# A change to a kernel

A Trainium2 kernel in Tile. Each change is traced through the code before it is run; then its result is given, and at the end why.

## The inputs

From the reference program:

~~~python
D_MODEL = 1024
BATCH = 1
SEQ = 2048
DEPTH = 2
N_EVEN = (DEPTH + 1) // 2
N_ODD = DEPTH // 2
NORM_EPS = 1e-6
RG_WIDTH = D_MODEL
RG_HEADS = 8
RG_HEAD_DIM = RG_WIDTH // RG_HEADS
RG_CONV = 4
RG_C = 8.0
RG_CONV_LEFT = 2
SC_WIDTH = D_MODEL
SC_CONV = 3
SC_CONV_LEFT = 1
EVEN_IN = 2 * RG_WIDTH + 4 * SC_WIDTH
EVEN_MIX = RG_WIDTH + SC_WIDTH
GLA_HEADS = 4
GLA_KEY = D_MODEL // 2
GLA_VAL = D_MODEL
GLA_DK = GLA_KEY // GLA_HEADS
GLA_DV = GLA_VAL // GLA_HEADS
GLA_RANK = 16
GLA_NORMALIZER = 16.0
GLA_CHUNK = 64
ODD_IN = 2 * GLA_KEY + 2 * GLA_VAL + 2 * GLA_RANK
kernel_name = 'hybrid_rglru_shortconv_gla_encoder'
_drawn_inputs = setup_inputs
def setup_inputs(seed: int = 0) -> dict:
    key = jax.random.key(seed)
    ks = jax.random.split(key, 20)
    nrm = jax.random.normal
    f32 = jnp.float32
    lam_a = jax.random.uniform(ks[8], (N_EVEN, 2, RG_WIDTH), f32, minval=0.9, maxval=0.999)
    lam_s = lam_a ** (1.0 / RG_C)
    rg_lambda = jnp.log(lam_s) - jnp.log1p(-lam_s)
    return {
        'x': nrm(ks[0], (BATCH, SEQ, D_MODEL), f32),
        'even_norm_pre': 1.0 + 0.05 * nrm(ks[1], (N_EVEN, D_MODEL), f32),
        'even_norm_post': 1.0 + 0.05 * nrm(ks[2], (N_EVEN, D_MODEL), f32),
        'even_w_in': nrm(ks[3], (N_EVEN, D_MODEL, EVEN_IN), f32) * D_MODEL ** -0.5,
        'rg_conv_w': nrm(ks[4], (N_EVEN, RG_CONV, RG_WIDTH), f32) * RG_CONV ** -0.5,
        'rg_conv_b': 0.01 * nrm(ks[5], (N_EVEN, RG_WIDTH), f32),
        'rg_gate_w': nrm(ks[6], (N_EVEN, 2, 2, RG_HEADS, RG_HEAD_DIM, RG_HEAD_DIM), f32) * RG_HEAD_DIM ** -0.5,
        'rg_gate_b': 0.01 * nrm(ks[7], (N_EVEN, 2, 2, RG_HEADS, RG_HEAD_DIM), f32),
        'rg_lambda': rg_lambda,
        'sc_conv_w': nrm(ks[9], (N_EVEN, SC_CONV, SC_WIDTH), f32) * SC_CONV ** -0.5,
        'even_w_out': nrm(ks[10], (N_EVEN, EVEN_MIX, D_MODEL), f32) * EVEN_MIX ** -0.5,
        'odd_norm_pre': 1.0 + 0.05 * nrm(ks[11], (N_ODD, D_MODEL), f32),
        'odd_norm_post': 1.0 + 0.05 * nrm(ks[12], (N_ODD, D_MODEL), f32),
        'odd_w_in': nrm(ks[13], (N_ODD, D_MODEL, ODD_IN), f32) * D_MODEL ** -0.5,
        'gla_w_gate_lr': nrm(ks[14], (N_ODD, 2, GLA_RANK, GLA_KEY), f32) * GLA_RANK ** -0.5,
        'gla_b_gate': 1.0 + 0.3 * nrm(ks[15], (N_ODD, 2, GLA_KEY), f32),
        'gla_norm_g': 1.0 + 0.05 * nrm(ks[16], (N_ODD, GLA_DV), f32),
        'odd_w_out': nrm(ks[17], (N_ODD, GLA_VAL, D_MODEL), f32) * GLA_VAL ** -0.5,
    }
def setup_inputs(seed=0):
    import zlib
    import numpy as np
    out = dict(_drawn_inputs(seed))
    spreads = {}
    factors = {'rg_gate_b': 8.0}
    for name, (base, spread) in spreads.items():
        noise = np.random.default_rng([zlib.crc32(name.encode()), seed]).standard_normal(out[name].shape)
        drawn = base * np.exp(spread * noise) if base else spread * noise
        out[name] = __import__('jax').numpy.asarray(drawn.astype(out[name].dtype))
    for name, factor in factors.items():
        out[name] = (out[name] * factor).astype(out[name].dtype)
    return out
~~~

## The kernel

This version passes the check below. Parts that the changes do not touch are left out, as marked.

~~~python
from contextlib import ExitStack
import concourse.bass as bass
import concourse.tile as tile
from concourse import mybir
from concourse._compat import with_exitstack
F32 = mybir.dt.float32
F16 = mybir.dt.float16
F32R = mybir.dt.float32r
I32 = mybir.dt.int32
U8 = mybir.dt.uint8
AF = mybir.ActivationFunctionType
ALU = mybir.AluOpType
PSUM = bass.MemoryType.PSUM
DRAM = bass.MemoryType.DRAM
T = 2048
D = 1024
NCH = 4
CH = 512
NSLOT = 23
EPS = 1e-6
C_GPRE, C_GPOST, C_CW, C_CB, C_GB, C_LAM, C_SW = 0, 8, 16, 48, 56, 88, 104
C_OPRE, C_OPOST, C_BG, C_HG, NPAR = 128, 136, 144, 152, 154
SETS = {
# ... lines 24 to 29 left out
HOME = {AF.Exp: 0, AF.Tanh: 2, AF.Sigmoid: 2, AF.Sqrt: 3, AF.Ln: 6, AF.Silu: 18}
class Ev:
    __slots__ = ("t",)
    def __init__(self):
        self.t = None
class Thread:
    __slots__ = ("gen", "prio", "ready", "req")
class Order:
    def __init__(self):
        self.free = {"P": 0.0, "A": 0.0, "V": 0.0, "G": 0.0, "D": 0.0}
        self.table = None
        self.logs = False
        self.load = None
        self.threads = []
        self.cur = None
        self.pools = {}
    def lacks(self, r):
        return len(r) > 2 and r[2] in HOME and (self.table is None or r[2] not in SETS[self.table][1])
    def pool(self, name, n, caps=None):
        self.pools[name] = dict(free=[(0.0, i) for i in range(n)], caps=dict(caps or {}), used={})
    def put(self, name, ident, role=None, t=None):
        p = self.pools[name]
        p["free"].append((self.cur.ready if t is None else t, ident))
        if role is not None:
            p["used"][role] -= 1
    def spawn(self, gen, prio=5):
        th = Thread()
        th.gen, th.prio, th.req = gen, prio, None
        th.ready = self.cur.ready if self.cur is not None else 0.0
        self.threads.append(th)
        self.threads.sort(key=lambda x: x.prio)
        outer = self.cur
        self.step(th, None)
        self.cur = outer
    def step(self, th, val):
        self.cur = th
        try:
            th.req = th.gen.send(val)
        except StopIteration:
            th.req = None
            if th in self.threads:
                self.threads.remove(th)
# ... lines 72 to 95 left out
    def run(self):
        while True:
            self.settle()
            if not self.threads:
                return
            best = None
            for th in self.threads:
# ... lines 103 to 118 left out
            if e == "A" and self.lacks(th.req):
                self.table = 6 if self.logs and th.req[2] == AF.Exp else HOME[th.req[2]]
                self.load(SETS[self.table][0])
            self.free[e] = st + cost
# ... lines 123 to 125 left out
def trunk_kernel(ctx: ExitStack, tc: tile.TileContext, xT, w_in, gate_w, w_out, odd_w, lr_w, lr_gw, odd_wo, params, outT):
    nc = tc.nc
    ctx.enter_context(tc.manual_schedule())
    S = Order()
    S.load = nc.scalar.preload_act_table_set
    cpool = ctx.enter_context(tc.tile_pool(name="cst", bufs=1))
    slots = ctx.enter_context(tc.tile_pool(name="slots", bufs=1))
    wpool = ctx.enter_context(tc.tile_pool(name="wts", bufs=1))
    pspool = ctx.enter_context(tc.tile_pool(name="psum", bufs=1, space=PSUM))
    drams = ctx.enter_context(tc.tile_pool(name="spill", bufs=1, space=DRAM))
# ... lines 136 to 138 left out
    S.pool("slot", NSLOT, dict(
        XC=4, TMP=4, H=8, XA=1, UA=1, UH=1, R=2, I=2, T=2, A=2, G=1, U=1, YH=1, GW=1, W4=1, Z0=2,
        WO=8, YC=6, YB=2, XR=2, H2=8, LM=1, V=3, WX=2, QS=2, E=4, SB=1, O=2, YL=1, TP=1,
        WO2=4, YC2=4, ZB=2, ZX=2))
    uid = [0]
    def nm(p):
        uid[0] += 1
        return f"{p}_{uid[0]}"
    class Slot:
        __slots__ = ("id", "role", "t")
    def get(role, shape, dt=F32):
        i = yield ("get", "slot", role)
        s = Slot()
        s.id, s.role = i, role
        s.t = slots.tile(shape, dt, tag=f"s{i}", name=nm(role))
        return s
    def put(s):
        S.put("slot", s.id, s.role)
    def bank(cls, shape=(128, 512)):
        i = yield ("get", "ps", cls)
        s = Slot()
        s.id, s.role = i, cls
        s.t = pspool.tile(list(shape), F32, tag=f"p{i}", name=nm("ps"))
        return s
    def unbank(s):
        S.put("ps", s.id, s.role)
    def wget(kind, shape, dt):
        i = yield ("get", kind, kind)
        s = Slot()
        s.id, s.role = i, kind
        s.t = wpool.tile(shape, dt, tag=f"{kind}{i}", name=nm(kind))
        return s
    def wput(s):
        S.put(s.role, s.id, s.role)
    def nfree(ap):
        n = 1
        for d in ap.shape[1:]:
            n *= d
        return n
    def act(out, in_, func, scale=1.0, bias=None, accum=None):
        n = nfree(in_)
        c = 0.18 + n * 0.00087
        if not isinstance(scale, float):
            c += 0.09
        kw = {}
        if bias is not None:
            kw["bias"] = bias
            c += 0.09
        if accum is not None:
            kw["accum_out"] = accum
            c += 0.2
        yield ("A", c, func)
        nc.scalar.activation(out=out, in_=in_, func=func, scale=scale, **kw)
    def stt(out, in0, scalar, in1, op0, op1):
        yield ("V", 0.06 + nfree(in0) * 0.00111)
        nc.vector.scalar_tensor_tensor(out=out, in0=in0, scalar=scalar, in1=in1, op0=op0, op1=op1)
    def tt(out, in0, in1, op):
        yield ("V", 0.06 + nfree(out) * 0.00111)
        nc.vector.tensor_tensor(out=out, in0=in0, in1=in1, op=op)
    def ts(out, in0, s1, s2, op0, op1=None, fast=True):
        yield ("V", 0.06 + nfree(in0) * (0.0006 if fast else 0.00111))
        if op1 is None:
            nc.vector.tensor_scalar(out=out, in0=in0, scalar1=s1, scalar2=None, op0=op0)
        else:
            nc.vector.tensor_scalar(out=out, in0=in0, scalar1=s1, scalar2=s2, op0=op0, op1=op1)
    def recip(out, in_):
        yield ("V", 0.06 + nfree(in_) * 0.0063)
        nc.vector.reciprocal(out=out, in_=in_)
    def dma(out, in_, nbytes):
        yield ("D", nbytes / 360e3)
        nc.sync.dma_start(out=out, in_=in_)
    def done(ev):
        ev.t = S.cur.ready
    par = cpool.tile([128, NPAR], F32, name="par")
    ones = cpool.tile([128, 128], F32, name="ones")
    ones_r = cpool.tile([128, 128], F32R, name="ones_r")
    ident = cpool.tile([128, 128], F32, name="ident")
    m2 = cpool.tile([128, 128], F32, name="m2")
    tri = cpool.tile([128, 128], U8, name="tri")
    epsb = cpool.tile([128, 2], F32, name="epsb")
    cl = cpool.tile([128, 32], F32, name="cl")
    ssq = cpool.tile([128, 16], F32, name="ssq")
    sex = cpool.tile([128, 16], I32, name="sex")
    sY = cpool.tile([128, 16], I32, name="sY")
    sW = cpool.tile([128, 16], I32, name="sW")
    gsc = cpool.tile([128, 16], F32, name="gsc")
    bng = cpool.tile([128, 8], F32, name="bng")
    crec = cpool.tile([128, 2, 16], F32, name="crec")
    sYf, sWf = sY.bitcast(F32), sW.bitcast(F32)
    def col(c):
        return par[:, c:c + 1]
    ev_par = Ev()
    ev_ones = Ev()
    def consts():
        yield from dma(par, params, 128 * NPAR * 4)
        yield ("V", 0.2)
        nc.vector.memset(ones, 1.0)
        nc.vector.tensor_copy(ones_r, ones)
        nc.vector.memset(epsb[:, 0:1], EPS)
        nc.vector.memset(epsb[:, 1:2], EPS / 4096.0)
        yield ("G", 1.0)
        nc.gpsimd.affine_select(out=ident, in_=ones, pattern=[[1, 128]], compare_op=ALU.is_equal,
                                fill=0.0, base=0, channel_multiplier=-1)
        nc.gpsimd.affine_select(out=m2, in_=ones, pattern=[[-1, 128]], compare_op=ALU.is_gt,
                                fill=0.0, base=0, channel_multiplier=1)
        yield ("V", 0.2)
        nc.vector.tensor_copy(tri, m2)
        nc.vector.tensor_tensor(out=m2, in0=ident, in1=ones, op=ALU.add)
        done(ev_ones)
    def lam_consts():
        yield ("w", evHp[2])
        lam = par[:, C_LAM:C_LAM + 16]
        c0, c1 = cl[:, 0:16], cl[:, 16:32]
        t0 = crec[:, 0, :]
        yield from act(c0, lam, AF.Abs)
        yield from act(c0, c0, AF.Sigmoid, scale=-1.0)
        yield ("V", 2.0)
        nc.vector.tensor_scalar(out=c1, in0=c0, scalar1=-1.0, scalar2=2.0, op0=ALU.mult, op1=ALU.add)
        nc.vector.reciprocal(out=c1, in_=c1)
        nc.vector.tensor_tensor(out=c0, in0=c0, in1=c1, op=ALU.mult)
        nc.vector.tensor_tensor(out=c1, in0=c0, in1=c0, op=ALU.mult)
# ... lines 260 to 273 left out
    W = {}
    W4 = [None]
    class Wt:
        def __init__(self):
            self.ev, self.s, self.raw, self.evr = Ev(), None, None, Ev()
    def w_loader(items):
        for i, (key, src) in enumerate(items):
            w = W[key]
            gw = key[0] == "gw"
            if key == order[0] or key == order[1]:
                yield ("w", evX[i][1])
            w.raw = yield from wget("raw", [128, 512] if gw else [128, 8, 128], F32)
            yield from dma(w.raw.t, src, (256 if gw else 512) * 1024)
            done(w.evr)
    def w_split(items, scale):
        for key, src in items:
            w = W[key]
            if key[0] == "gw":
# ... lines 292 to 295 left out
                t = GW[g].t[:, j]
                yield from act(t[:, 0], w.raw.t, AF.Copy, scale=256.0)
                yield from stt(t[:, 1], w.raw.t, 256.0, t[:, 0], ALU.mult, ALU.subtract)
                wput(w.raw)
                if j == 3:
# ... lines 301 to 306 left out
                w.s = Slot()
                w.s.id, w.s.role, w.s.t = None, None, W4[0].t[:, order.index(key) - 3]
            else:
                w.s = yield from wget("hl", [128, 2, 8, 128], F16)
            yield from act(w.s.t[:, 0], w.raw.t, AF.Copy, scale=scale)
            yield from stt(w.s.t[:, 1], w.raw.t, scale, w.s.t[:, 0], ALU.mult, ALU.subtract)
            wput(w.raw)
            done(w.ev)
    H = [[None, None] for _ in range(NCH)]
    evH = [Ev() for _ in range(NCH)]
    XC = [None] * NCH
    def ones_mm(cls, rhss):
        b = yield from bank(cls)
        for i, r in enumerate(rhss):
            n = nfree(r)
            yield ("P", 0.86 * n / CH)
            nc.tensor.matmul(b.t[:, 0:n], lhsT=ones, rhs=r, start=(i == 0), stop=(i == len(rhss) - 1))
        return b
    PIECES = [(0, 256), (256, 256), (512, 512), (1024, 512), (1536, 512)]
    evX = [[Ev(), Ev()] for _ in PIECES]
    evHp = [Ev() for _ in PIECES]
    def ones_mm2(cls, src, s2):
        n = nfree(src)
        yield from act(s2[:, 0], src, AF.Copy)
        yield from tt(s2[:, 1], src, s2[:, 0].bitcast(F32), ALU.subtract)
        b = yield from bank(cls)
        yield ("P", 0.44 * n / CH)
        for i in range(2):
            nc.tensor.matmul(b.t[:, 0:n], lhsT=ones_r, rhs=s2[:, i], start=(i == 0), stop=(i == 1))
        return b
    def x_loader():
        for p, (t0, n) in enumerate(PIECES):
            c, o = t0 // CH, t0 % CH
            if o == 0:
                XC[c] = []
            for hf in range(2):
                if o == 0:
                    s = yield from get("XC", [128, 4, CH])
                    XC[c].append(s)
                yield from dma(XC[c][hf].t[:, :, o:o + n],
                               xT[hf * 4:hf * 4 + 4, :, t0:t0 + n].rearrange("k p t -> p k t"), 2048 * n)
                done(evX[p][hf])
            if p < 2:
                yield ("w", W[order[p]].evr)
    XR0 = {}
    evHh = [[Ev(), Ev()] for _ in PIECES]
    def hi_part(x, h):
        yield from act(h[:, :, 0], x, AF.Copy)
    evR0 = [Ev() for _ in PIECES]
    def norm_sum():
        for p, (t0, n) in enumerate(PIECES):
            c, o = t0 // CH, t0 % CH
            sq = []
            for hf in range(2):
                yield ("w", evX[p][hf])
                s = yield from get("TMP", [128, 4, CH])
                sq.append(s)
                yield from act(s.t[:, :, 0:n], XC[c][hf].t[:, :, o:o + n], AF.Square)
            yield from tt(sq[0].t[:, :, 0:n], sq[0].t[:, :, 0:n], sq[1].t[:, :, 0:n], ALU.add)
            put(sq[1])
            b = yield from bank("fg")
            yield from tt(sq[0].t[:, 0:2, 0:n], sq[0].t[:, 0:2, 0:n], sq[0].t[:, 2:4, 0:n], ALU.add)
            nk = 2
            if n < CH:
                yield from tt(sq[0].t[:, 0, 0:n], sq[0].t[:, 0, 0:n], sq[0].t[:, 1, 0:n], ALU.add)
                nk = 1
            yield ("P", 0.86 * nk * n / CH)
            for k in range(nk):
                nc.tensor.matmul(b.t[:, 0:n], lhsT=ones, rhs=sq[0].t[:, k, 0:n], start=(k == 0), stop=(k == nk - 1))
            r = sq[0].t[:, 0, 0:n]
            yield from act(r, b.t[:, 0:n], AF.Sqrt, scale=1.0 / (1024 * 4096), bias=epsb[:, 1:2])
            unbank(b)
            XR0[p] = sq[0]
            done(evR0[p])
    def norm_in():
        for p, (t0, n) in enumerate(PIECES):
            c, o = t0 // CH, t0 % CH
            yield ("w", evR0[p])
            r = XR0[p].t[:, 0, 0:n]
            yield from recip(r, r)
            xs = [XC[c][hf].t[:, :, o:o + n] for hf in range(2)]
            if o == 0:
                for hf in range(2):
                    H[c][hf] = yield from get("H", [128, 4, 2, CH], F16)
            hs = [H[c][hf].t[:, :, :, o:o + n] for hf in range(2)]
            for hf in range(2):
                for k in range(4):
                    yield from stt(xs[hf][:, k], xs[hf][:, k], col(C_GPRE + hf * 4 + k), r, ALU.mult, ALU.mult)
                S.spawn(hi_part(xs[hf], hs[hf]), 0)
            for hf in range(2):
                yield from tt(hs[hf][:, :, 1], xs[hf], hs[hf][:, :, 0], ALU.subtract)
                done(evHh[p][hf])
                if o + n == CH:
                    put(XC[c][hf])
            put(XR0[p])
            done(evHp[p])
            if o + n == CH:
                done(evH[c])
    P = {}
    evP = {}
    def proj_atom(key, c, w, hh, cls="bg", ev2=None):
        b = yield from bank(cls)
        n = 0
        for hf in range(2):
            if hf and ev2 is not None:
                yield ("w", ev2)
            yield ("P", 12 * 0.2165)
            for kk in range(4):
                k = hf * 4 + kk
                hi, lo = hh[c][hf].t[:, kk, 0], hh[c][hf].t[:, kk, 1]
                wh, wl = w.s.t[:, 0, k], w.s.t[:, 1, k]
                nc.tensor.matmul(b.t, lhsT=wh, rhs=hi, start=(n == 0), stop=False)
                nc.tensor.matmul(b.t, lhsT=wh, rhs=lo, start=False, stop=False)
                nc.tensor.matmul(b.t, lhsT=wl, rhs=hi, start=False, stop=(n == 7))
                n += 1
        P[key, c] = b
# ... lines 423 to 434 left out
    BASE = dict(xa=0, za=8, xb=16, gb=24, gc=32, zb=40)
# ... lines 436 to 448 left out
    def bg_even():
        first = order[:5]
        bs = []
        for key in first:
            b = yield from bank("bg")
            bs.append(b)
        for p in range(2):
            for b, key, hf in [(b, key, hf) for b, key in zip(bs, first) for hf in range(2)]:
                w = W[key]
                yield ("w", w.ev)
                yield ("w", evHh[p][hf])
                yield ("P", 12 * 0.11)
                sl = slice(p * 256, p * 256 + 256)
                for k in range(hf * 4, hf * 4 + 4):
                    hi, lo = H[0][k // 4].t[:, k % 4, 0, sl], H[0][k // 4].t[:, k % 4, 1, sl]
                    wh, wl = w.s.t[:, 0, k], w.s.t[:, 1, k]
                    nc.tensor.matmul(b.t[:, sl], lhsT=wh, rhs=hi, start=(k == 0), stop=False)
                    nc.tensor.matmul(b.t[:, sl], lhsT=wh, rhs=lo, start=False, stop=False)
                    nc.tensor.matmul(b.t[:, sl], lhsT=wl, rhs=hi, start=False, stop=(k == 7))
                if p == 1 and hf == 1:
                    P[key, 0] = b
                    done(evP[key, 0])
        for c in range(1, NCH):
            for key in first:
                yield ("w", W[key].ev)
                yield ("w", evHh[c + 1][0])
                yield from proj_atom(key, c, W[key], H, ev2=evHh[c + 1][1])
# ... lines 476 to 478 left out
        for key in order[5:]:
            yield ("w", W[key].ev)
            for c in range(NCH):
                yield from proj_atom(key, c, W[key], H)
# ... lines 483 to 488 left out
    GW = {}
    evGW = [Ev(), Ev()]
    evGWfree = Ev()
    KORD = []
    for c in range(8):
        KORD += [("sc", c), ("rg", c)] if c < 7 else [("rg", c), ("sc", c)]
    KIDX = {k: i for i, k in enumerate(KORD)}
    y_d = [drams.tile([128, 2, T], F16, tag=f"y{i}", name=f"yd{i}") for i in range(16)]
    evY = [Ev() for _ in range(16)]
    evS = [Ev() for _ in range(16)]
    def yfin(ki, y):
        yh = yield from get("YH", [128, T])
        yield from act(yh.t, y.t, AF.Square, accum=ssq[:, ki:ki + 1])
# ... lines 502 to 513 left out
        hi, lo = yv[:, 0:T], yv[:, T:2 * T]
        yield from act(hi, y.t, AF.Copy, scale=sYf[:, ki:ki + 1])
        yield from stt(lo, y.t, sYf[:, ki:ki + 1], hi, ALU.mult, ALU.subtract)
        put(y)
        yield from dma(y_d[ki].rearrange("p a t -> p (a t)"), yv, 2 ** 20)
# ... lines 519 to 521 left out
    UA, UH = {}, {}
    evUA = [Ev() for _ in range(8)]
    RI = {}
    evRI = {}
    HD = {}
# ... lines 527 to 553 left out
    def gate_mm(c, dg, ch):
        g = GW[c // 4]
        b = yield from bank("fg")
        yield ("P", 3 * 0.2165)
        wh, wl = g.t[:, c % 4, 0, dg * 128:(dg + 1) * 128], g.t[:, c % 4, 1, dg * 128:(dg + 1) * 128]
        hi, lo = UH[c].t[:, 0, ch * CH:(ch + 1) * CH], UH[c].t[:, 1, ch * CH:(ch + 1) * CH]
        nc.tensor.matmul(b.t, lhsT=wh, rhs=hi, start=True, stop=False)
        nc.tensor.matmul(b.t, lhsT=wh, rhs=lo, start=False, stop=False)
        nc.tensor.matmul(b.t, lhsT=wl, rhs=hi, start=False, stop=True)
        return b
# ... lines 564 to 574 left out
                    def sig(s=s, d=d, g=g, evq=evq, bq=bq, c=c):
                        for ch in range(NCH):
                            yield ("w", evq[ch])
                            yield from act(s.t[:, ch * CH:(ch + 1) * CH], bq[ch].t, AF.Sigmoid, scale=2.0 ** -12,
                                           bias=col(C_GB + (d * 2 + g) * 8 + c))
                            unbank(bq[ch])
                        done(evRI[c, d, g])
# ... lines 582 to 593 left out
    def rg_dir(c, d):
        R, I = RI[c, d, 0], RI[c, d, 1]
# ... lines 596 to 599 left out
        yield from act(tt_.t, R.t, AF.Tanh, scale=ca)
# ... lines 601 to 606 left out
        yield from act(a.t, R.t, AF.Exp, scale=cn)
# ... lines 608 to 624 left out
    def z_first():
        for k in ("zb", "za"):
            Z0[k] = yield from get("Z0", [128, T])
        for ch in range(NCH):
            for k in ("zb", "za"):
                yield ("w", evP[(k, 0), ch])
                b = P.pop(((k, 0), ch))
                yield from act(Z0[k].t[:, ch * CH:(ch + 1) * CH], b.t, AF.Silu, scale=U16)
                unbank(b)
        for k in ("zb", "za"):
            done(evZ0[k])
# ... lines 636 to 658 left out
    def sc_main():
        for c in range(8):
# ... lines 661 to 688 left out
            for ch in range(NCH):
# ... lines 690 to 694 left out
                yield from act(u.t[:, sl], b.t, AF.Silu, scale=U16)
                unbank(b)
                yield from tt(g.t[:, sl], g.t[:, sl], u.t[:, sl], ALU.mult)
            put(u)
            yield from yfin(KIDX[("sc", c)], g)
    WO = {}
    evWO = [Ev() for _ in range(16)]
    def krow(ki):
        kind, c = KORD[ki]
        return c * 128 if kind == "rg" else 1024 + c * 128
    evWR = [Ev() for _ in range(16)]
    WR = {}
    def wo_loader():
        for ki in range(16):
            WR[ki] = yield from wget("raw", [128, 1024], F32)
            r0 = krow(ki)
            yield from dma(WR[ki].t, w_out[r0:r0 + 128, :], 512 * 1024)
            done(evWR[ki])
    def wo_split():
        yield ("w", evAlloc)
        for ki in range(16):
            if ki % 2 == 0:
                WO[ki // 2] = yield from get("WO", [128, 2, 2, 1024], F16)
            yield ("w", evWR[ki])
            yield ("w", evS[ki])
            t = WO[ki // 2].t[:, ki % 2]
            yield from act(t[:, 0], WR[ki].t, AF.Copy, scale=sWf[:, ki:ki + 1])
            yield from stt(t[:, 1], WR[ki].t, sWf[:, ki:ki + 1], t[:, 0], ALU.mult, ALU.subtract)
            wput(WR[ki])
            done(evWO[ki])
    YC = {}
# ... lines 726 to 741 left out
    OB = {}
    def wo_mm(b, ki, m, yc, start, stop):
        wt = WO[ki // 2].t[:, ki % 2]
        hi, lo = yc[:, 0], yc[:, 1]
        wh, wl = wt[:, 0, m * 128:(m + 1) * 128], wt[:, 1, m * 128:(m + 1) * 128]
        nc.tensor.matmul(b.t, lhsT=wh, rhs=hi, start=start, stop=False)
        nc.tensor.matmul(b.t, lhsT=wh, rhs=lo, start=False, stop=False)
        nc.tensor.matmul(b.t, lhsT=wl, rhs=hi, start=False, stop=stop)
    def bg_wo():
        yield ("w", ev_proj)
        S.pools["ps"]["caps"].update(bg=6, fg=2)
        for c in range(NCH):
            if c == 0:
                bs = []
                for m in range(4):
                    b = yield from bank("bg")
                    bs.append(b)
                for ki in range(16):
# ... lines 760 to 770 left out
            for m in ms:
                b = yield from bank("bg")
                for q in range(4):
                    for j in range(4):
# ... lines 775 to 786 left out
    x1_d = [[drams.tile([128, 4, CH], F32, tag=f"x1{c}{h}", name=f"x1{c}{h}") for h in range(2)] for c in range(NCH)]
# ... lines 788 to 790 left out
    XR = {}
    evXR = {(c, h): Ev() for c in range(NCH) for h in range(2)}
    def xr_loader():
        yield ("w", evAlloc)
        yield ("w", ev_proj)
        for c in range(NCH):
            for hf in range(2):
                s = yield from get("XR", [128, 4, CH])
                XR[c, hf] = s
                yield from dma(s.t, xT[hf * 4:hf * 4 + 4, :, c * CH:(c + 1) * CH].rearrange("k p t -> p k t"), 2 ** 20)
                done(evXR[c, hf])
    def evac_norm(obs, evs, yb, tmp, scale, g, n=CH):
        for m in range(8):
            yield ("w", evs[m])
            b = obs[m]
            yield from act(yb[m // 4].t[:, m % 4], b.t[:, 0:n], AF.Copy, scale=g[:, m:m + 1])
            j = 0 if m == 0 else 1 + m % 3
            yield from act(tmp.t[:, j], b.t[:, 0:n], AF.Square, scale=scale)
            unbank(b)
            if m:
                yield from tt(tmp.t[:, 0], tmp.t[:, 0], tmp.t[:, j], ALU.add)
    def post_even():
        yield ("w", ev_proj)
        for c in range(NCH):
            yb = []
            for _ in range(2):
                s = yield from get("YB", [128, 4, CH])
                yb.append(s)
            tmp = yield from get("TMP", [128, 4, CH])
            yield from evac_norm({m: _LazyOB(OB, c, m) for m in range(8)}, [evO[c, m] for m in range(8)], yb, tmp, 2.0 ** -13, gsc[:, 0:8])
            b = yield from ones_mm("fg", [tmp.t[:, 0]])
            r = tmp.t[:, 1]
            yield from act(r, b.t, AF.Sqrt, scale=1.0 / 1024, bias=epsb[:, 0:1])
            unbank(b)
            yield from recip(r, r)
            for hf in range(2):
                yield ("w", evXR[c, hf])
                x, y = XR[c, hf].t, yb[hf].t
                yield from tt(y, y, r[:, None, :].to_broadcast([128, 4, CH]), ALU.mult)
                yield from tt(x, x, y, ALU.add)
                yield from act(y, x, AF.Square)
                yield from dma(x1_d[c][hf], x, 2 ** 20)
                if hf:
                    done(evX1[c])
            yield from tt(yb[0].t, yb[0].t, yb[1].t, ALU.add)
            y = yb[0].t
            yield from tt(y[:, 0:2], y[:, 0:2], y[:, 2:4], ALU.add)
            yield from tt(y[:, 0], y[:, 0], y[:, 1], ALU.add)
            b = yield from ones_mm("fg", [y[:, 0]])
            put(yb[1])
            yield from act(r, b.t, AF.Sqrt, scale=1.0 / (1024 * 4096), bias=epsb[:, 1:2])
            unbank(b)
            put(yb[0])
            yield from recip(r, r)
            for hf in range(2):
                x = XR[c, hf].t
                for k in range(4):
                    yield from stt(x[:, k], x[:, k], col(C_OPRE + hf * 4 + k), r, ALU.mult, ALU.mult)
                h = yield from get("H2", [128, 4, 2, CH], F16)
                H2[c][hf] = h
                yield from act(h.t[:, :, 0], x, AF.Copy)
                yield from tt(h.t[:, :, 1], x, h.t[:, :, 0], ALU.subtract)
                put(XR[c, hf])
            put(tmp)
            done(evH2[c])
    class _LazyOB:
        def __init__(self, d, c, m):
            self.d, self.k = d, (c, m)
        t = property(lambda s: s.d[s.k].t)
        id = property(lambda s: s.d[s.k].id)
        role = property(lambda s: s.d[s.k].role)
    odd_order = [("lr", 0)]
    for hd in range(4):
        if hd == 0:
            odd_order += [("q", hd), ("k", hd), ("va", hd), ("vb", hd)]
# ... lines 866 to 876 left out
    OB_ = dict(q=0, k=4, va=8, vb=9, r=16)
    def osrc(key):
        if key[0] == "lr":
            return lr_w
        if key[0] in ("va", "vb"):
            return odd_w[OB_[key[0]] + 2 * key[1]]
        return odd_w[OB_[key[0]] + key[1]]
    items_odd = [(key, osrc(key)) for key in odd_order]
    W["wz", 0] = Wt()
    items_odd.insert(3, (("wz", 0), lr_gw))
    WV = {}
# ... lines 888 to 890 left out
    def w_split_odd():
        yield ("w", ev_proj)
        for key, _ in items_odd:
            w = W[key]
            if key[0] == "wz":
# ... lines 896 to 905 left out
                raw = w.raw.t.rearrange("p k m -> p (k m)").rearrange("p (d n) -> p d n", d=2)
                yield from act(wz, raw, AF.Copy, scale=256.0)
                yield from stt(wz[32:64], raw[32:64], 256.0, wz[32:64], ALU.mult, ALU.subtract)
                wput(w.raw)
                done(w.ev)
                continue
            if key[0] in ("va", "vb"):
# ... lines 913 to 918 left out
                t = WV[hd].t
                yield from act(t[:, :, 0, o:o + 128], w.raw.t, AF.Copy, scale=1024.0)
                yield from stt(t[:, :, 1, o:o + 128], w.raw.t, 1024.0, t[:, :, 0, o:o + 128], ALU.mult, ALU.subtract)
                wput(w.raw)
                if o:
                    done(evWV[hd])
            else:
                yield ("w", w.evr)
                w.s = yield from wget("hl", [128, 2, 8, 128], F16)
                yield from act(w.s.t[:, 0], w.raw.t, AF.Copy, scale=1024.0)
                yield from stt(w.s.t[:, 1], w.raw.t, 1024.0, w.s.t[:, 0], ALU.mult, ALU.subtract)
                wput(w.raw)
                done(w.ev)
    def v_atom(hd, tp):
        b = yield from bank("bg", (128, 2, 256))
        for i in range(2):
            tk = tp * 2 + i
            c, o = tk // 4, (tk % 4) * 128
            yield ("P", 24 * 0.1095)
            for k in range(8):
                h = H2[c][k // 4].t
                hi, lo = h[:, k % 4, 0, o:o + 128], h[:, k % 4, 1, o:o + 128]
                wh, wl = WV[hd].t[:, k, 0], WV[hd].t[:, k, 1]
                nc.tensor.matmul(b.t[:, i], lhsT=hi, rhs=wh, start=(k == 0), stop=False)
                nc.tensor.matmul(b.t[:, i], lhsT=hi, rhs=wl, start=False, stop=False)
                nc.tensor.matmul(b.t[:, i], lhsT=lo, rhs=wh, start=False, stop=(k == 7))
        VP[hd, tp] = b
        done(evV[hd, tp])
    VP = {}
    evV = {(hd, tp): Ev() for hd in range(4) for tp in range(8)}
    ev_oproj = Ev()
    def bg_odd():
        yield ("w", ev_proj)
        def mt(key, cs):
            yield ("w", W[key].ev)
            for c in cs:
                yield ("w", evH2[c])
                yield from proj_atom(key, c, W[key], H2)
            if cs[-1] == NCH - 1:
                wput(W[key].s)
        def vt(hd, tps):
            yield ("w", evWV[hd])
            for tp in tps:
                yield ("w", evH2[tp // 2])
                yield from v_atom(hd, tp)
# ... lines 964 to 966 left out
        S.logs = True
# ... lines 968 to 972 left out
        def rt(hd):
            ka, kb = ("r", 2 * hd), ("r", 2 * hd + 1)
            yield ("w", W[ka].ev)
            yield ("w", W[kb].ev)
            for c in range(NCH):
                yield from proj_atom(ka, c, W[ka], H2)
                yield from proj_atom(kb, c, W[kb], H2)
            wput(W[ka].s)
            wput(W[kb].s)
# ... lines 982 to 997 left out
    LM = {}
    WZ = {}
    evLR = Ev()
    def lr_thread():
        yield ("w", ev_wodone)
        yield ("w", W["wz", 0].ev)
        lr, mask = LM[0]
        for c in range(NCH):
            yield ("w", evP[("lr", 0), c])
            b = P.pop((("lr", 0), c))
            sl = slice(c * CH, (c + 1) * CH)
            yield from act(lr[:, sl], b.t, AF.Copy, scale=2.0 ** -12)
            yield from stt(lr[64:96, sl], b.t[64:96], 2.0 ** -12, lr[64:96, sl], ALU.mult, ALU.subtract)
            unbank(b)
        done(evLR)
    QK = {}
    evQ = [Ev() for _ in range(4)]
    evK = [Ev() for _ in range(4)]
    def qk_thread():
        yield ("w", ev_wodone)
        for hd in range(4):
            for key, ev, sc in ((("q", hd), evQ, U16 * 128.0 ** -0.5), (("k", hd), evK, U16)):
                s = yield from get("QS", [128, T])
                QK[key] = s
                for c in range(NCH):
                    yield ("w", evP[key, c])
                    b = P.pop((key, c))
                    yield from act(s.t[:, c * CH:(c + 1) * CH], b.t, AF.Copy, scale=sc)
                    unbank(b)
                done(ev[hd])
    V = {}
# ... lines 1029 to 1045 left out
    QE, KE, CR = {}, {}, {}
    evE = {(hd, d): Ev() for hd in range(4) for d in range(2)}
    CRT = [[cpool.tile([128, 16], F32, name=f"cr{i}{d}") for d in range(2)] for i in range(2)]
# ... lines 1049 to 1064 left out
        yield from act(t1.t, t1.t, AF.Exp, scale=-1.0)
        yield from act(t1.t, t1.t, AF.Ln, bias=1.0)
# ... lines 1067 to 1087 left out
        yield from act(rng, rng, AF.Exp, scale=-1.0 / 16)
        yield from act(t1.t, t2.t, AF.Exp, scale=-1.0 / 16)
        yield from act(t2.t, t2.t, AF.Exp, scale=1.0 / 16)
# ... lines 1091 to 1095 left out
    O = {}
    def phase1_all():
        yield ("w", ev_proj)
        for hd in range(4):
            S.spawn(phase1(hd, 0), 3)
            S.spawn(phase1(hd, 1), 3)
            S.spawn(gla(hd), 2)
            yield ("w", evE[hd, 0])
            yield ("w", evE[hd, 1])
            put(QK["q", hd])
            put(QK["k", hd])
            yield ("w", evGLA[hd])
    def gla(hd):
# ... lines 1109 to 1111 left out
        xs = yield from get("WX", [128, 16, 128])
# ... lines 1113 to 1121 left out
        SB = lambda n: sfb.t[:, 4 + n % 4]
        SF = lambda n: sfb.t[:, n % 4]
# ... lines 1124 to 1131 left out
        def scores():
            for q in (3, 0, 2, 1):
                bs = []
                for d in range(2):
                    b = yield from bank("fg", (128, 4, 128))
                    bs.append(b)
                    yield ("P", 4 * 0.218)
                    for j in range(4):
                        n = q * 4 + j
                        nc.tensor.matmul(b.t[:, j], lhsT=ke[d][:, n], rhs=qe[d][:, n], start=True, stop=True)
                x = xs.t[:, q * 4:q * 4 + 4]
                yield from tt(x, bs[0].t, m2[:, None, :].to_broadcast([128, 4, 128]), ALU.mult)
                unbank(bs[0])
                yield ("V", 0.63)
                nc.vector.copy_predicated(x, tri[:, None, :].to_broadcast([128, 4, 128]), bs[1].t)
                unbank(bs[1])
                done(evSc[q])
        def transposes(d):
            for q in ((0, 1, 2, 3) if d == 0 else (3, 2, 1, 0)):
                yield ("w", evSc[q])
                b = yield from bank("fg", (128, 4, 128))
                yield ("P", 4 * 0.218)
                for j in range(4):
                    nc.tensor.transpose(out=b.t[:, j], in_=ke[d][:, q * 4 + j], identity=ident)
                yield from act(ke[d][:, q * 4:q * 4 + 4], b.t, AF.Copy)
                unbank(b)
                done(evT[d, q])
        def states(d):
# ... lines 1160 to 1162 left out
            for n in ns:
# ... lines 1164 to 1166 left out
                if d == 1 and n + 3 <= 14:
                    yield ("w", evOb[n + 3])
                b = yield from bank("fg", (128, 256))
                yield ("P", 0.434)
                nc.tensor.matmul(b.t, lhsT=ke[d][:, n], rhs=vv(n), start=True, stop=True)
                if d == 0:
                    dst, prev = SF(n + 1), SF(n)
                else:
                    dst, prev = SB(n - 1), SB(n)
                if done_first:
                    yield from tt(dst, b.t, prev, ALU.add)
                    yield from act(dst, dst, AF.Copy, scale=crt[:, n:n + 1])
                else:
                    yield from act(dst, b.t, AF.Copy, scale=crt[:, n:n + 1])
                done_first = True
                unbank(b)
                done(evSF[n + 1] if d == 0 else evSB[n - 1])
        def outs_b():
            for n2 in range(7, -1, -1):
                b = yield from bank("fg", (128, 2, 2, 128))
                ni = 1 if n2 == 7 else 2
                for i in range(ni - 1, -1, -1):
# ... lines 1189 to 1191 left out
                    for et in range(2):
                        nc.tensor.matmul(b.t[:, et, i], lhsT=SB(n)[:, et * 128:et * 128 + 128], rhs=qe[1][:, n],
                                         start=True, stop=True)
                    done(evOb[n])
                for et in range(2):
                    yield from act(o[et].t[:, n2 * 256:n2 * 256 + ni * 128],
                                   b.t[:, et, 0:ni].rearrange("p i t -> p (i t)"), AF.Copy)
                unbank(b)
                done(evB[n2])
        def outs_f():
            for n2 in range(8):
                b = yield from bank("fg", (128, 2, 2, 128))
                for i in range(2):
                    n = 2 * n2 + i
# ... lines 1206 to 1209 left out
                    for et in range(2):
                        es = slice(et * 128, et * 128 + 128)
                        nc.tensor.matmul(b.t[:, et, i], lhsT=vv(n)[:, es], rhs=xs.t[:, n], start=True, stop=(n == 0))
                        if n:
                            nc.tensor.matmul(b.t[:, et, i], lhsT=SF(n)[:, es], rhs=qe[0][:, n], start=False, stop=True)
                    done(evOf[n])
                yield ("w", evB[n2])
                ni = 1 if n2 == 7 else 2
                for et in range(2):
                    dst = o[et].t[:, n2 * 256:n2 * 256 + ni * 128]
                    yield from tt(dst, b.t[:, et, 0:ni].rearrange("p i t -> p (i t)"), dst, ALU.add)
                    if ni == 1:
                        yield from act(o[et].t[:, 1920:2048], b.t[:, et, 1], AF.Copy)
                unbank(b)
                if n2 % 2:
                    done(evOc[n2 // 2])
# ... lines 1226 to 1237 left out
        for s in V[hd]:
            put(s)
        put(xs)
        put(sfb)
        done(evGLA[hd])
        if hd == 3:
            S.pools["ps"]["caps"].update(bg=6)
    evPost = [Ev() for _ in range(4)]
    def gpost(hd, o, evOc):
        if hd:
            yield ("w", evPost[hd - 1])
        yield ("w", evOc[0])
        tp = yield from get("TP", [128, 4, CH])
        evR = [Ev() for _ in range(NCH)]
        S.spawn(gpost_out(hd, o, tp, evR), 3)
        tq = None
        for c in range(NCH):
            yield ("w", evOc[c])
            if c == 3:
                tq = yield from get("SB", [128, 4, CH])
            x, f = tp.t[:, c], tp.t[:, c + 1] if c < 3 else tq.t[:, 0]
            sl = slice(c * CH, (c + 1) * CH)
            yield from act(x, o[0].t[:, sl], AF.Square)
            yield from act(f, o[1].t[:, sl], AF.Square)
            yield from tt(x, x, f, ALU.add)
            b = yield from ones_mm("fg", [x])
            yield from act(x, b.t, AF.Sqrt, scale=1.0 / 256, bias=epsb[:, 0:1])
            unbank(b)
            if c == 3:
                TQ[hd] = tq
                done(evTQ[hd])
            for i in range(4):
                yield from recip(x[:, i * 128:i * 128 + 128], x[:, i * 128:i * 128 + 128])
            done(evR[c])
    TQ = {}
    evTQ = [Ev() for _ in range(4)]
    def gpost_out(hd, o, tp, evR):
        yield ("w", evTQ[hd])
        yl = None
        for c in range(NCH):
            yield ("w", evR[c])
            sl = slice(c * CH, (c + 1) * CH)
            if c % 2 == 0:
                yl = yield from get("YL", [128, 2, 2, 2, CH], F16)
            for et in range(2):
                i = 2 * hd + et
                g = TQ[hd].t[:, 1 + (2 * c + et) % 3]
                yield ("w", evP[("r", i), c])
                b = P.pop((("r", i), c))
                yield from act(g, b.t, AF.Silu, scale=U16)
                unbank(b)
                ot = o[et].t[:, sl]
                yield from stt(ot, ot, col(C_HG + et), tp.t[:, c], ALU.mult, ALU.mult)
                yield from tt(ot, ot, g, ALU.mult)
                y = yl.t[:, c % 2, et]
                yield from act(y[:, 0], ot, AF.Copy, scale=16.0)
                yield from stt(y[:, 1], ot, 16.0, y[:, 0], ALU.mult, ALU.subtract)
                yield from dma(yo_d[i][:, :, sl], y, 256 * 1024)
                done(evYO[i, c])
# ... lines 1297 to 1303 left out
    yo_d = [drams.tile([128, 2, T], F16, tag=f"yo{i}", name=f"yod{i}") for i in range(8)]
    evYO = {(i, c): Ev() for i in range(8) for c in range(NCH)}
    WQ = {}
    evWQ = [Ev() for _ in range(8)]
    WQR = {}
    evWQR = [Ev() for _ in range(8)]
    def wq_loader():
        for k in range(8):
            WQR[k] = yield from wget("raw", [128, 1024], F32)
            yield from dma(WQR[k].t, odd_wo[k * 128:(k + 1) * 128, :], 512 * 1024)
            done(evWQR[k])
    def wq_split():
        yield ("w", evGLA[3])
        for k in range(8):
            if k % 2 == 0:
                WQ[k // 2] = yield from get("WO2", [128, 2, 2, 1024], F16)
            yield ("w", evWQR[k])
            t = WQ[k // 2].t[:, k % 2]
            yield from act(t[:, 0], WQR[k].t, AF.Copy, scale=1024.0)
            yield from stt(t[:, 1], WQR[k].t, 1024.0, t[:, 0], ALU.mult, ALU.subtract)
            wput(WQR[k])
            done(evWQ[k])
    YC2 = {}
    evYC2 = {(c, k): Ev() for c in range(NCH) for k in range(8)}
    def yc2_loader():
        yield ("w", evGLA[3])
        for c in range(NCH):
            for q in range(2):
                s = yield from get("YC2", [128, 4, 2, CH], F16)
                YC2[c, q] = s
                for j in range(4):
                    k = q * 4 + j
                    yield ("w", evYO[k, c])
                    yield from dma(s.t[:, j], yo_d[k][:, :, c * CH:(c + 1) * CH], 256 * 1024)
                    done(evYC2[c, k])
    BLK = [(0, 512), (512, 512), (1024, 512), (1536, 256), (1792, 256)]
    evF = {(c, m): Ev() for c in range(len(BLK)) for m in range(8)}
    FB = {}
    def wq_mm(b, k, m, yc, start, stop, o=0, n=CH):
        wt = WQ[k // 2].t[:, k % 2]
        hi, lo = yc[:, 0, o:o + n], yc[:, 1, o:o + n]
        wh, wl = wt[:, 0, m * 128:(m + 1) * 128], wt[:, 1, m * 128:(m + 1) * 128]
        out = b.t[:, 0:n]
        nc.tensor.matmul(out, lhsT=wh, rhs=hi, start=start, stop=False)
        nc.tensor.matmul(out, lhsT=wh, rhs=lo, start=False, stop=False)
        nc.tensor.matmul(out, lhsT=wl, rhs=hi, start=False, stop=stop)
    def bg_wq():
        yield ("w", ev_oproj)
        for blk, (t0, n) in enumerate(BLK):
            c, o = t0 // CH, t0 % CH
            if blk == 0:
                bs = []
                for m in range(4):
                    b = yield from bank("bg")
                    bs.append(b)
                for k in range(8):
# ... lines 1360 to 1370 left out
            for m in ms:
                b = yield from bank("bg")
                for q in range(2):
                    for j in range(4):
# ... lines 1375 to 1383 left out
    ZX = {}
    evZX = {(c, h): Ev() for c in range(NCH) for h in range(2)}
    def zx_loader():
        yield ("w", ev_oproj)
        for c in range(NCH):
            for hf in range(2):
                yield ("w", evX1[c])
                s = yield from get("ZX", [128, 4, CH])
                ZX[c, hf] = s
                yield from dma(s.t, x1_d[c][hf], 2 ** 20)
                done(evZX[c, hf])
    def post_odd():
        yield ("w", ev_oproj)
        for blk, (t0, n) in enumerate(BLK):
            c, o = t0 // CH, t0 % CH
            yb = []
            for _ in range(2):
                s = yield from get("ZB", [128, 4, n])
                yb.append(s)
            tmp = yield from get("TMP", [128, 4, n])
            yield from evac_norm({m: _LazyOB(FB, blk, m) for m in range(8)}, [evF[blk, m] for m in range(8)], yb, tmp,
                                 2.0 ** -14, gsc[:, 8:16], n)
            b = yield from ones_mm("fg", [tmp.t[:, 0]])
            r = tmp.t[:, 1]
            yield from act(r, b.t[:, 0:n], AF.Sqrt, scale=1.0 / 1024, bias=epsb[:, 0:1])
            unbank(b)
            yield from recip(r, r)
            for hf in range(2):
                yield ("w", evZX[c, hf])
                x, y = ZX[c, hf].t[:, :, o:o + n], yb[hf].t
                yield from tt(y, y, r[:, None, :].to_broadcast([128, 4, n]), ALU.mult)
                yield from tt(x, x, y, ALU.add)
                yield from dma(outT[hf * 4:hf * 4 + 4, :, t0:t0 + n].rearrange("k p t -> p k t"), x, 2048 * n)
                if o + n == CH:
                    put(ZX[c, hf])
                put(yb[hf])
            put(tmp)
    def all_loads():
        yield from w_loader(items_even)
        yield from wo_loader()
        yield from w_loader(items_odd)
        yield from wq_loader()
    S.spawn(x_loader(), 0)
    S.spawn(consts(), 0)
    S.spawn(lam_consts(), 3)
    S.spawn(all_loads(), 2)
    S.spawn(w_split(items_even, 1024.0), 2)
    S.spawn(norm_sum(), 1)
# ... lines 1432 to 1454 left out
def _pack(inp):
    import numpy as np
    def cols(a, n):
        return np.reshape(a, (n, 128)).T
    x = inp
    return np.ascontiguousarray(np.concatenate([
        cols(x["even_norm_pre"], 8),
        cols(x["even_norm_post"], 8),
# ... lines 1463 to 1472 left out
def _tiles(w, n):
    import numpy as np
    return np.ascontiguousarray(np.reshape(w, (8, 128, n, 128)).transpose(2, 1, 0, 3))
def kernel(**inputs):
    import numpy as np
# ... lines 1478 to 1502 left out
    args = {k: nc.dram_tensor(k, a.shape, mybir.dt.from_np(a.dtype), kind="ExternalInput").ap()
            for k, a in arrays.items()}
    out = nc.dram_tensor("outT", (8, 128, 2048), F32, kind="ExternalOutput").ap()
    with tile.TileContext(nc) as tc:
        trunk_kernel(tc, outT=out, **args)
    r = _run(nc, [arrays], core_ids=[0])
    got = np.reshape(r.results[0]["outT"], (1024, 2048))
    return np.ascontiguousarray(got.T)[None]
~~~

## The check

Each version is built for the chip and then run in the instruction-level simulator with its race detector on. The run must end, and the outputs must be finite and agree with the reference within bounds. A version can fail by a data race, a semaphore race, a deadlock, NaN or inf, wrong values, a read of memory that it has not written, or a refusal by the build. The simulator fills memory that was never written with NaN and refuses most reads of bytes that still belong to an earlier tile. Tile gives a tile its slot at its first write; tiles of one tag take their slots in the order in which the code first writes them, while other ready work may be reordered; a deadlock over slots is found when the kernel is built.

## Change 1, to the kernel above

~~~diff
--- before.py
+++ after.py
@@ -201,9 +201,10 @@
             nc.vector.tensor_scalar(out=out, in0=in0, scalar1=s1, scalar2=None, op0=op0)
         else:
             nc.vector.tensor_scalar(out=out, in0=in0, scalar1=s1, scalar2=s2, op0=op0, op1=op1)
-    def recip(out, in_):
-        yield ("V", 0.06 + nfree(in_) * 0.0063)
-        nc.vector.reciprocal(out=out, in_=in_)
+    def rsq(out, b, scale, eps):
+        yield from act(out, b.t[:, 0:nfree(out)], AF.Ln, scale=scale, bias=epsb[:, eps:eps + 1])
+        unbank(b)
+        yield from act(out, out, AF.Exp, scale=-0.5)
     def dma(out, in_, nbytes):
         yield ("D", nbytes / 360e3)
         nc.sync.dma_start(out=out, in_=in_)
@@ -211,7 +212,6 @@
         ev.t = S.cur.ready
     par = cpool.tile([128, NPAR], F32, name="par")
     ones = cpool.tile([128, 128], F32, name="ones")
-    ones_r = cpool.tile([128, 128], F32R, name="ones_r")
     ident = cpool.tile([128, 128], F32, name="ident")
     m2 = cpool.tile([128, 128], F32, name="m2")
     tri = cpool.tile([128, 128], U8, name="tri")
@@ -233,7 +233,6 @@
         yield from dma(par, params, 128 * NPAR * 4)
         yield ("V", 0.2)
         nc.vector.memset(ones, 1.0)
-        nc.vector.tensor_copy(ones_r, ones)
         nc.vector.memset(epsb[:, 0:1], EPS)
         nc.vector.memset(epsb[:, 1:2], EPS / 4096.0)
         yield ("G", 1.0)
@@ -325,15 +324,6 @@
     PIECES = [(0, 256), (256, 256), (512, 512), (1024, 512), (1536, 512)]
     evX = [[Ev(), Ev()] for _ in PIECES]
     evHp = [Ev() for _ in PIECES]
-    def ones_mm2(cls, src, s2):
-        n = nfree(src)
-        yield from act(s2[:, 0], src, AF.Copy)
-        yield from tt(s2[:, 1], src, s2[:, 0].bitcast(F32), ALU.subtract)
-        b = yield from bank(cls)
-        yield ("P", 0.44 * n / CH)
-        for i in range(2):
-            nc.tensor.matmul(b.t[:, 0:n], lhsT=ones_r, rhs=s2[:, i], start=(i == 0), stop=(i == 1))
-        return b
     def x_loader():
         for p, (t0, n) in enumerate(PIECES):
             c, o = t0 // CH, t0 % CH
@@ -374,8 +364,7 @@
             for k in range(nk):
                 nc.tensor.matmul(b.t[:, 0:n], lhsT=ones, rhs=sq[0].t[:, k, 0:n], start=(k == 0), stop=(k == nk - 1))
             r = sq[0].t[:, 0, 0:n]
-            yield from act(r, b.t[:, 0:n], AF.Sqrt, scale=1.0 / (1024 * 4096), bias=epsb[:, 1:2])
-            unbank(b)
+            yield from rsq(r, b, 1.0 / (1024 * 4096), 1)
             XR0[p] = sq[0]
             done(evR0[p])
     def norm_in():
@@ -383,7 +372,6 @@
             c, o = t0 // CH, t0 % CH
             yield ("w", evR0[p])
             r = XR0[p].t[:, 0, 0:n]
-            yield from recip(r, r)
             xs = [XC[c][hf].t[:, :, o:o + n] for hf in range(2)]
             if o == 0:
                 for hf in range(2):
@@ -820,9 +808,7 @@
             yield from evac_norm({m: _LazyOB(OB, c, m) for m in range(8)}, [evO[c, m] for m in range(8)], yb, tmp, 2.0 ** -13, gsc[:, 0:8])
             b = yield from ones_mm("fg", [tmp.t[:, 0]])
             r = tmp.t[:, 1]
-            yield from act(r, b.t, AF.Sqrt, scale=1.0 / 1024, bias=epsb[:, 0:1])
-            unbank(b)
-            yield from recip(r, r)
+            yield from rsq(r, b, 1.0 / 1024, 0)
             for hf in range(2):
                 yield ("w", evXR[c, hf])
                 x, y = XR[c, hf].t, yb[hf].t
@@ -838,10 +824,8 @@
             yield from tt(y[:, 0], y[:, 0], y[:, 1], ALU.add)
             b = yield from ones_mm("fg", [y[:, 0]])
             put(yb[1])
-            yield from act(r, b.t, AF.Sqrt, scale=1.0 / (1024 * 4096), bias=epsb[:, 1:2])
-            unbank(b)
+            yield from rsq(r, b, 1.0 / (1024 * 4096), 1)
             put(yb[0])
-            yield from recip(r, r)
             for hf in range(2):
                 x = XR[c, hf].t
                 for k in range(4):
@@ -1261,13 +1245,10 @@
             yield from act(f, o[1].t[:, sl], AF.Square)
             yield from tt(x, x, f, ALU.add)
             b = yield from ones_mm("fg", [x])
-            yield from act(x, b.t, AF.Sqrt, scale=1.0 / 256, bias=epsb[:, 0:1])
-            unbank(b)
+            yield from rsq(x, b, 1.0 / 256, 0)
             if c == 3:
                 TQ[hd] = tq
                 done(evTQ[hd])
-            for i in range(4):
-                yield from recip(x[:, i * 128:i * 128 + 128], x[:, i * 128:i * 128 + 128])
             done(evR[c])
     TQ = {}
     evTQ = [Ev() for _ in range(4)]
@@ -1405,9 +1386,7 @@
                                  2.0 ** -14, gsc[:, 8:16], n)
             b = yield from ones_mm("fg", [tmp.t[:, 0]])
             r = tmp.t[:, 1]
-            yield from act(r, b.t[:, 0:n], AF.Sqrt, scale=1.0 / 1024, bias=epsb[:, 0:1])
-            unbank(b)
-            yield from recip(r, r)
+            yield from rsq(r, b, 1.0 / 1024, 0)
             for hf in range(2):
                 yield ("w", evZX[c, hf])
                 x, y = ZX[c, hf].t[:, :, o:o + n], yb[hf].t
~~~

### Trace

1. Hunks in order.
 - `recip` is removed. `rsq(out, b, scale, eps)` appears: Ln from a PSUM bank into `out`, `unbank(b)`, then Exp in place with scale -0.5.
 - The `ones_r` tile (128x128 F32R, pool `cst`) goes, and with it its `tensor_copy` in `consts`.
 - `ones_mm2` goes.
 - `norm_sum`: Sqrt plus `unbank` becomes `rsq(r, b, 1/(1024*4096), 1)`. `norm_in` loses `recip(r, r)`.
 - `post_even`: two Sqrt/recip pairs become `rsq`, with eps columns 0 and 1.
 - `gpost`: Sqrt plus four 128-wide recips becomes `rsq(x, b, 1/256, 0)`. The `done(evTQ[hd])` now stands after Exp.
 - `post_odd`: Sqrt and recip become `rsq(r, b, 1/1024, 0)`.
 No pool tag, cap or bank class changes.

2. Is the formula right? Before, `out` was 1/sqrt(scale*b + eps). Now Ln gives ln(scale*b + eps), and Exp with scale -0.5 gives (scale*b + eps)^(-1/2). For `norm_sum`, eps column 1 is `EPS / 4096.0` and scale is 1/(1024*4096). An x of mean square 1 gives about 2^-12, Ln about -8.32, Exp(4.16) = 64, which is the factor the old pair gave. For `gpost`, column 0 is 1e-6 and scale 1/256, as before. `post_even` passes 0 then 1, and `post_odd` passes 0, each matching its removed bias. The Ln argument is a sum of squares times a positive scale plus a positive bias, so it cannot be zero or negative. That closes NaN from the log.

3. Is the accuracy enough? The Trainium skill's ScalarE page gives `exp` a 400 ULP budget with 165 measured, roughly 2e-5 relative, while Sqrt measured 58. The printed pages of that skill give no Ln figure. An absolute Ln error e becomes a relative error e/2. The kernel already passes with Exp and Ln on the GLA gate path, `act(t1.t, t1.t, AF.Ln, bias=1.0)`. The check's bounds are not printed, so a small residual doubt stays here.

4. Shapes. `b.t[:, 0:nfree(out)]`: in `norm_sum`, `r = sq[0].t[:, 0, 0:n]` has n = 256, 256, 512, 512, 512, and the matmul wrote `b.t[:, 0:n]`. In `post_odd`, `tmp` is [128, 4, n], with n = 512 for the first block, 512 for a middle one and 256 for the last. `ones_mm` writes `b.t[:, 0:n]` with n from `nfree(r)`. In `post_even` and `gpost` n is 512. So every column read was written. `act` takes `nfree(in_)`, a plain 2-D view, without trouble.

5. Operand legality. ScalarE reads fp32 PSUM and writes fp32 SBUF, then runs SBUF to SBUF in place. The bias is a `[128,1]` fp32 column, `epsb[:, eps:eps + 1]`. `epsb` is created after `def rsq`, but the closure resolves at call time. The memsets of both columns stay in `consts`, in the same block as `memset(ones, 1.0)`. The first `rsq` follows a matmul that uses `ones`, so its place relative to the memsets is unchanged.

6. Who still uses the removed names? Every printed `recip` call is removed by the diff. `lam_consts` calls `nc.vector.reciprocal` directly. No printed line calls `ones_mm2` or reads `ones_r` outside the removed blocks. Left-out lines in `rg_dir`, `rg_join`, `yfin` and others cannot be searched, and nothing printed points there.

7. Activation tables. Ln has HOME 6. After it, Exp is tested by `lacks` against `SETS[6][1]`. The line `self.table = 6 if self.logs and th.req[2] == AF.Exp` uses set 6 for Exp, which fits the Trainium skill's statement that one set holds exp and ln. If another thread switches the table between Ln and Exp, `lacks` is evaluated again for Exp and a load is emitted. Before `S.logs`, an Exp that lacks its table takes set 0, which is also right. Only time is at stake.

8. Does `unbank(b)` between Ln and Exp release the bank early? Exp reads `out`, not `b`. The Ln has been emitted before `unbank`, so a later tenant's first matmul follows it in code order, and Tile inserts the wait. The order is safe.

9. Events. `done(evR0[p])` comes after Exp is emitted, so `norm_in` starts its stts on the finished r. `done(evR[c])` in `gpost` also follows Exp. For c == 3, `TQ[hd] = tq` follows `rsq`. `f` in `tq.t[:, 0]` was consumed by the tt earlier, and `gpost_out` uses indices 1 + (2c+et)%3, that is 1 to 3. No overlap arises.

10. Does shifted timing expose an emission order that lacks an event? In `norm_in`, `S.spawn(hi_part(xs[hf], hs[hf]), 0)` is followed by `tt(hs[hf][:, :, 1], xs[hf], hs[hf][:, :, 0], ...)` with no wait between them. The ACT copy must be emitted before that tt.
 - For n = 512, four stts of 0.63 put the first tt 2.5 after the spawn. Square costs about 1.96, and Ln without a load about 0.7. A copy at priority 0 starts in time if ties go by priority.
 - For n = 256 the gap is 4 * 0.344 = 1.38.
 - At p = 0 the squares of piece 1 cost 1.07 each, inside the gap.
 - At p = 1, Square of piece 2 (1.96) begins when Exp ends, at 0. The stts also begin at 0, the spawn falls at 1.38, ACT frees at 1.96, and the tt starts no earlier than 2.75.
 Another vector op in front could move the spawn toward a second Square, which leaves little margin. The selection lines of `run` are left out, so no failure follows.

11. Correction to step 10: the first Ln may carry a table load, which lengthens it, but it precedes r itself and so delays the stts equally. Later Ln and Exp of this phase find set 6 still loaded, since Copy and Square are not in HOME.

12. Deadlock. No `get`, `bank` or event wait is added. Every bank is released once, now inside `rsq`, and all five printed sites drop their own `unbank(b)`. There is no double release.

13. Weighing. Formula, shapes, releases and events close. The riskiest access is the tt on the hi part in `norm_in`, held only by emission timing. The hand-run trips put the priority-0 copy ahead of it, with `S.spawn(hi_part(xs[hf], hs[hf]), 0)` as the line that closes it. The forecast is that the version passes, with doubt left for schedule shifts and accuracy.

Verdict before the run: it passes the check (chance of passing: 77 in 100).

### Result

The version read memory that it had not written, or went out of bounds.

~~~text
RuntimeError: Attempt to read data for sbuf tensor H_19_162 (id: 36) accessed memory that's uninitialized
~~~

## Trying a fix

The message names an H tile, `H_19_162` with id 36, read before it was written; it tells neither piece nor half. Step 10 picked the right pair but ruled it safe. `norm_in` spawns `hi_part`, then runs four stts and emits the tt that reads `hs[hf][:, :, 0]`, with no event between. For n = 256 the four stts last 4 * 0.344 = 1.38, while one Square of a 512-column piece holds ACT for 0.18 + 2048 * 0.00087 = 1.96. If that Square starts only a little before the spawn, the tt is likely picked ahead of the Copy, priority 0 or not. Removing `recip(r, r)`, 1.67 at n = 256, likely brought them together. The repair must put the Copy's emission before the tt. An event per half does this, and also before `put(XC[c][hf])`.

~~~diff
--- before.py
+++ after.py
@@ -341,6 +341,7 @@
     XR0 = {}
     evHh = [[Ev(), Ev()] for _ in PIECES]
-    def hi_part(x, h):
+    def hi_part(x, h, ev):
         yield from act(h[:, :, 0], x, AF.Copy)
+        done(ev)
     evR0 = [Ev() for _ in PIECES]
     def norm_sum():
@@ -378,9 +379,11 @@
                     H[c][hf] = yield from get("H", [128, 4, 2, CH], F16)
             hs = [H[c][hf].t[:, :, :, o:o + n] for hf in range(2)]
+            evC = [Ev(), Ev()]
             for hf in range(2):
                 for k in range(4):
                     yield from stt(xs[hf][:, k], xs[hf][:, k], col(C_GPRE + hf * 4 + k), r, ALU.mult, ALU.mult)
-                S.spawn(hi_part(xs[hf], hs[hf]), 0)
+                S.spawn(hi_part(xs[hf], hs[hf], evC[hf]), 0)
             for hf in range(2):
+                yield ("w", evC[hf])
                 yield from tt(hs[hf][:, :, 1], xs[hf], hs[hf][:, :, 0], ALU.subtract)
                 done(evHh[p][hf])
~~~

Each tt is now emitted only after its Copy, whatever occupies ACT, so Tile sees a write before the read. `hi_part` takes no slot or bank and waits for nothing, so the new wait cannot close a cycle. No tile is added. The remaining doubt is a later pair ordered only by timing in left-out lines, which the first fault may have hidden, and the accuracy of Ln with Exp. Chance of passing: 84 in 100.

The patched version passed the check.

The run confirms that ordering each Copy before its tt is enough to pass; it shows neither which half or piece failed nor which ACT operation came between, and the patched version was not run on a chip. The patch cures the fault and gives up nothing of the change, since the tt needs that Copy anyway. The "four stts" gap fits the first half; for the second, a tt of 1.20 stands between.

## Why change 1 failed

Instructions are emitted in the order of `Order`'s modelled clock, and Tile orders a read only behind a write that was emitted earlier. In the printed code, no `Ev` orders the spawned thread's Copy against the tt in `norm_in`, so the tt could be emitted first. The same lines had no event before the change either, and only the modelled times had put each Copy first. How `run` chooses among ready threads stands in left-out lines, so the exact schedule that failed cannot be worked out from the print. A chip would be harmed: the low part would be computed from stale bytes.

The trace in hindsight. Step 10 found the right pair and closed it wrongly. It tested only the first half's copy against the first tt, assumed that the Square of piece 2 starts exactly at 0, and named only another vector op in front as a way to lose the margin. Its own clock for piece 1 refutes this: a single Square beginning between 0.79 and 1.38 holds ACT past 2.75. The second copy, spawned at 2.75 with its tt at 3.95, was never timed. If ACT is free at 1.38, it idles from 2.45 to 2.75, and a Square of 1.96 can start there with no extra vector op.

Step 13 then named `S.spawn(hi_part(xs[hf], hs[hf]), 0)` as the closing line, but a spawn with priority 0 cannot interrupt an ACT operation already chosen. The printed code showed that neither `hi_part` nor the tt names an event, while the diff removed `recip` just ahead of them.

Step 11's claim that set 6 stays loaded for Exp rests on `SETS`, whose entries are not printed. It also passes over `lam_consts`, whose `AF.Sigmoid` (`HOME` 2) waits only for `evHp[2]` and so may change the table before the last piece's Ln. Step 7's "Only time is at stake" is also too weak here: if the modelled clock counts a load, as step 11 supposes, the load can change the order of emission, and in this version that order decided whether the tt read written bytes.

To carry over. When a change alters the modelled times in a kernel whose emission order follows a modelled clock, check that every consumer of a spawned thread's output is emitted after it by an event, directly or through a chain, or by the code's own order. A gap in modelled time is no such order; where a version rests on one, time every pair, not only the first half.
